# A change to a kernel

A Trainium2 kernel in raw Bass. Each change is traced through the code before it is run; then its result is given, and at the end why.

## The inputs

From the reference program:

~~~python
D_MODEL = 1024
BATCH = 1
SEQ = 256
DEPTH = 1
N_META = 16
D_MIX = D_MODEL
D_HYENA = D_MIX // 2
D_HGRN = D_MIX - D_HYENA
HYENA_ORDER = 2
SHORT_CONV = 3
FILTER_EMB = 33
FILTER_BANDS = (FILTER_EMB - 1) // 2
FILTER_HIDDEN = 64
DECAY_TARGET = 1e-2
FAST_DECAY_PCT = 0.3
SLOW_DECAY_PCT = 1.5
HGRN_HEAD_DIM = 128
HGRN_HEADS = D_HGRN // HGRN_HEAD_DIM
CHUNK = 64
N_GROUPS = 8
EXPERTS_PER_GROUP = 8
N_EXPERTS = N_GROUPS * EXPERTS_PER_GROUP
TOP_K = 2
D_EXPERT = D_MODEL // 2
MOE_BLOCK = 128
D_HYENA_PROJ = (HYENA_ORDER + 1) * D_HYENA
D_HGRN_PROJ = 5 * D_HGRN
D_IN_PROJ = D_HYENA_PROJ + D_HGRN_PROJ
EPS = 1e-6
DEPTH_2 = 2
N_MEM = 256
N_BRANCH = 5
BRANCH_WIDTH = D_MODEL // 2
N_HEADS = 4
HEAD_DIM = BRANCH_WIDTH // N_HEADS
SB_BLOCK = 128
GMLP_BLOCK = 128
GM_GROUPS = 4
CONV_WIDTH = 4
ROPE_BASE = 10000.0
_first_inputs = second_inputs
_narrow_inputs = second_inputs
_drawn_inputs = setup_inputs
def setup_inputs(seed=0):
    out = dict(first_inputs(seed))
    for name, value in second_inputs(seed + 1).items():
        if name != "x":
            out[name + "_2"] = value
    return out
def setup_inputs(seed=0):
    import zlib
    import numpy as np
    out = dict(_drawn_inputs(seed))
    spreads = {}
    factors = {'lb_bwd': 4.615,
     'b_fgate_2': 26.088,
     'hgrn_norm': 3.975,
     'filt_freq': 3.375,
     'hyena_norm': 2.772,
     'norm_ffn': 3.011}
    for name, (base, spread) in spreads.items():
        noise = np.random.default_rng([zlib.crc32(name.encode()), seed]).standard_normal(out[name].shape)
        drawn = base * np.exp(spread * noise) if base else spread * noise
        out[name] = jnp.asarray(drawn.astype(out[name].dtype))
    for name, factor in factors.items():
        out[name] = (out[name] * factor).astype(out[name].dtype)
    return out
~~~

## The kernel

This version passes the check below. Parts that the changes do not touch are left out, as marked.

~~~python
import math
from contextlib import ExitStack
import numpy as np
import concourse.bass as bass
from concourse import mybir
F32 = mybir.dt.float32
I32 = mybir.dt.int32
ALU = mybir.AluOpType
ACT = mybir.ActivationFunctionType
AX = mybir.AxisListType.X
P = 128
D = 1024
KD = D // P
SEQ = 256
META = 16
T = META + SEQ
HALF = D // 2
HY = 3 * HALF // P
# ... lines 19 to 24 left out
NF = T
TW = [P, P, T - 2 * P]
NE, NG, EPG = 64, 8, 8
# ... lines 28 to 31 left out
LAYERS = 2
NH, HD = 4, 128
# ... lines 34 to 49 left out
LEAD, WOVEN, STRIPS = 8, 24, 32
# ... lines 51 to 54 left out
HEAD_SUMS = ((3, 0), (3, 1), (2, 1), (6, 0))
# ... lines 56 to 62 left out
SHARED_W = 28300
class Pack:
    def __init__(self):
        self.parts, self.at, self.n = [], {}, 0
# ... lines 67 to 70 left out
        self.at[name] = (self.n, a.shape[1])
# ... lines 72 to 79 left out
def shape_constants():
# ... lines 81 to 95 left out
    half = HD // 2
# ... lines 97 to 116 left out
    for at, kt, qs in ((0, 0, np.arange(SEQ)), (SEQ, 1, np.arange(P, SEQ))):
# ... lines 118 to 172 left out
class Chain:
    def __init__(self, eng, sem):
        self.eng, self.sem, self.base, self.n = eng, sem, 0, 0
# ... lines 176 to 178 left out
    def link(self, ins):
        self.tick(ins)
        self.eng.wait_ge(self.sem, self.base + self.n)
    def turn(self, i, per, start):
        self.base, self.n = start + i * per, 0
    def end_turn(self, per):
        assert self.n == per, (self.sem, self.n)
class Layout:
    def __init__(self, arena, at=0):
        self.arena, self.at = arena, at
    def take(self, *dims):
        n = int(np.prod(dims))
        v = self.arena[:, self.at:self.at + n]
        self.at += n
        if len(dims) == 2:
            v = v.rearrange("p (a b) -> p a b", b=dims[1])
        elif len(dims) == 3:
            v = v.rearrange("p (a b c) -> p a b c", b=dims[1], c=dims[2])
        return v
def norm_squares(act, src, squares, done):
    act.activation(squares, src, ACT.Square).then_inc(done, 1)
def norm_sum(pe, ones, squares, n, out, done):
    for k in range(n):
        last = pe.matmul(out, ones, squares[:, k, :], start=(k == 0), stop=(k == n - 1))
    last.then_inc(done, 1)
def norm_rstd(act, chain, out, total, width, eps, done):
    chain.link(act.activation(out, total, ACT.Ln, bias=eps, scale=1.0 / width))
    act.activation(out, out, ACT.Exp, scale=-0.5).then_inc(done, 1)
def build_program(nc, d, spot):
    with ExitStack() as ctx:
        named = {}
        def sem(name):
            if name not in named:
                named[name] = nc.alloc_semaphore(name)
            return named[name]
        ring = ctx.enter_context(nc.sbuf_tensor("ring", [P, RING, WSLOT], F32))
        arena = ctx.enter_context(nc.sbuf_tensor("arena", [P, SHARED_W], F32))
        rounds = ctx.enter_context(nc.sbuf_tensor("rounds", [P, 2], I32))
        pos_i = ctx.enter_context(nc.sbuf_tensor("pos_i", [P, SEQ], I32))
        ps = ctx.enter_context(nc.psum_tensor("ps", [P, 8, 512], F32))
# ... lines 219 to 225 left out
        rstd = lay.take(T)
# ... lines 227 to 229 left out
        free_at = lay.at
# ... lines 231 to 233 left out
        def P1(name, i=None, rows=P):
            at, w = spot["first"][name]
            return param1[0:rows, at:at + w] if i is None else param1[0:rows, at + i:at + i + 1]
        ident, ones, eps = C("ident"), C("ones"), C("eps")
# ... lines 238 to 240 left out
        conv = m1.take(HY, T)
# ... lines 242 to 249 left out
        def xr(v):
            return v.rearrange("p a b -> p (a b)")
# ... lines 252 to 298 left out
        ly.at = kept_at
        rt_q, rt_k, rt_v = ly.take(4, SEQ), ly.take(4, SEQ), ly.take(2, HALF)
        ly.at = kept_at + 2 * KD * SEQ
        hn_mem = ly.take(SEQ)
# ... lines 303 to 309 left out
        mem_t0 = kept.take(KD, SEQ)
# ... lines 311 to 359 left out
        def P2(l, name, i=0, rows=P, row=0):
            at, w = spot["layer"][name]
            return param2[row:row + rows, l * w_param2 + at + i:l * w_param2 + at + i + 1]
# ... lines 363 to 380 left out
        def layer_unit(sp, u):
            width = 3072 if any(plan.merge_unit <= u < plan.out_unit for plan in plans) else WSLOT
            sp.dma_start(unit_slot(u)[:, 0:width], d["w_layers"][u, :, 0:width]).then_inc(w3_in[u % RING2], 16)
        def layers_sync(sp):
# ... lines 385 to 388 left out
            for k in range(0, KD, 2):
                sp.wait_ge(sem("x_out"), (LAYERS - 1) * KD + k + 2)
                sp.dma_start(out[:, k:k + 2, :], x_tok[:, k:k + 2, :]).then_inc(sem("out"), 16)
            sp.wait_ge(sem("out"), 16 * KD // 2)
        def layers_pe(pe):
            for plan in plans:
# ... lines 395 to 470 left out
                for hd in range(NH):
# ... lines 472 to 475 left out
                    bank = ps[:, 4 + hd % 2, :]
                    pe.matmul(bank[:, 0:3 * P], C("notbefore"), sb_sp, start=True, stop=False, skip_group_check=True)
                    pe.matmul(bank[:, P:SEQ], ones, sb_sp[:, SEQ:3 * P], start=False, stop=True, skip_group_check=True).then_inc(sem("sr_ps"), 1)
# ... lines 479 to 549 left out
                for hd in range(NH):
# ... lines 551 to 557 left out
                    causal_sum(ps[:, 4 + hd % 2, SEQ:2 * SEQ], lambda kt: ones, ml_w[:, hd % 2, :]).then_inc(sem("mo_ps"), 1)
# ... lines 559 to 570 left out
                for i, src in enumerate((rt_q, rt_q, rt_k, rt_k)):
                    pe.matmul(ps[:, 2 + i, :], C("rot"), xr(src[:, 2 * (i % 2):2 * (i % 2) + 2, :]), start=True, stop=True).then_inc(sem("rr_ps"), 1)
# ... lines 573 to 626 left out
                pe.matmul(ps[:, 2, 0:SEQ], ones, post_sq[:, 0, :], start=True, stop=True).then_inc(sem("ss_post"), 1)
        def layers_act(act):
# ... lines 629 to 631 left out
            for plan in plans:
# ... lines 633 to 635 left out
                def take(name, i, dst, scale=None):
                    j = job(name, i)
                    job_done(act, j)
                    src = ps[:, j % 2, :] if name in ON_TOKENS else ps[:, j % 2, 0:SEQ]
                    if name == "sb_v":
                        scale = pre_col[:, i:i + 1]
                    ins = act.copy(dst, src) if scale is None else act.mul(dst, src, scale)
                    ins.then_inc(sem(f"job_out{j % 2}"), 1)
                def exp_neg(name, i):
                    j = job(name, i)
                    job_done(act, j)
                    act.activation(esig[:, j % 2, :], ps[:, j % 2, 0:SEQ], ACT.Exp, scale=-1.0).then_inc(sem("jexp"), 1)
                if l == 0:
                    for k in range(KD):
                        act.activation(an[:, k, :], x_tok[:, k, :], ACT.Square, scale=P1("norm_final", k)).then_inc(sem("sq_pre"), 1)
                        act.activation(post_sq[:, k, :], x_tok[:, k, :], ACT.Square).then_inc(sem("sq_last"), 1)
                else:
                    for k in range(KD):
                        act.wait_ge(sem("x_out"), (l - 1) * KD + k + 1)
                        act.mul(x_gain[:, k, :], x_tok[:, k, :], P2(l, "norm_pre", k)).then_inc(sem("x_gain"), 1)
                        act.activation(an[:, k, :], x_tok[:, k, :], ACT.Square).then_inc(sem("sq_pre"), 1)
                for dst, name in ((w_if, "w_if"), (gm_ws, "gm_ws")):
                    act.dma_start(xr(dst), d[name][l]).then_inc(sem("in_layer"), 16)
                act.dma_start(xr(gm_rows), d["gm_rows"][l].partition_broadcast(P)).then_inc(sem("in_rows"), 16)
                if l == 0:
                    act.dma_start(late, d["late"]).then_inc(sem("in_late"), 16)
                    act.dma_start(xr(mem_raw), d["mem"]).then_inc(sem("in_mem_again"), 16)
                w("ss_pre", 1, 1)
                norm_rstd(act, lc, rstd[:, 0:SEQ], ps[:, 3, 0:SEQ], D, eps if l else C("eps_squared"), sem("pre_r"))
                if l == 0:
                    norm_rstd(act, lc, esig[:, 0, :], ps[:, 3, SEQ:2 * SEQ], D, eps, sem("final_r"))
                w("col_ps", 1, 1)
                act.copy(pre_col, ps[:, 2, 0:2]).then_inc(sem("pre_col"), 1)
# ... lines 669 to 681 left out
                act.activation(gm_mv[:, :, 1], gm_mv[:, :, 1], ACT.Exp, scale=-0.5).then_inc(sem("gm_r"), 1)
                for i in range(4):
                    take("sb_k", i, sb_k[:, i, :])
                def sb_softplus(hd):
                    w("sz_ps", NH, hd + 1)
                    act.copy(sb_z[:, hd % 2, :], ps[:, 2 + hd % 2, 0:3 * P]).then_inc(sem("sb_zc"), 1)
# ... lines 688 to 692 left out
                    act.activation(sb_sp, sb_sp, ACT.Ln, bias=ones[:, 0:1]).then_inc(sem("sb_ln"), 1)
# ... lines 694 to 697 left out
                for hd in range(NH):
# ... lines 699 to 702 left out
                    act.activation(sb_w, sb_w, ACT.Exp).then_inc(sem("sb_e"), 1)
# ... lines 704 to 718 left out
                for hd in range(NH):
                    take("ml_q", hd, wide[:, hd, 3:3 + SEQ])
                    w("xt_ps", NH, hd + 1)
                    act.copy(xr(xa_t[:, hd % 2]), ps[:, 4 + hd % 2, :]).then_inc(sem("xa_t"), 1)
# ... lines 723 to 726 left out
                act.activation(wide_flat, ml_qk, ACT.Exp, scale=-1.0).then_inc(sem("ml_qke"), 1)
# ... lines 728 to 730 left out
                act.activation(wide_flat, wide_flat, ACT.Exp, scale=-1.0).then_inc(sem("ml_qks"), 1)
# ... lines 732 to 734 left out
                act.activation(ml_g[0:4, 2, :], ml_g[0:4, 2, :], ACT.Ln, bias=ones[0:4, 0:1]).then_inc(sem("mg_l"), 1)
                take("ml_v", 1, ml_v[:, 1, :])
                for i in range(4):
                    j = job("ml_o", i)
                    job_done(act, j)
                    act.activation(ml_o[:, i, :], ps[:, j % 2, 0:SEQ], ACT.Exp, scale=-1.0).then_inc(sem(f"job_out{j % 2}"), 1)
                w("mg_r", 2, 2)
                act.activation(ml_rows[0:4, SEQ:2 * SEQ], ml_rows[0:4, SEQ:2 * SEQ], ACT.Exp).then_inc(sem("mg_e"), 1)
                w("mc_ps", 1, 1)
                act.copy(ml_col, ps[:, 3, 0:8]).then_inc(sem("ml_col"), 1)
                def ml_decays(hd):
                    w("ml_dx", 2 * NH, 2 * hd + 2)
                    act.activation(ml_w[:, hd % 2, :], ml_w[:, hd % 2, :], ACT.Exp).then_inc(sem("ml_de"), 1)
                    if hd >= 2:
                        w("ml_h", NH, hd - 1)
                    act.copy(ml_exm[:, hd % 2, :], ps[:, 2 + 4 * (hd % 2), SEQ:2 * SEQ]).then_inc(sem("ml_exm"), 1)
# ... lines 751 to 754 left out
                for hd in range(NH):
# ... lines 756 to 760 left out
                    act.activation(hn_sq[:, hd, :], ml_q[:, hd, :], ACT.Square).then_inc(sem("mlh_sq"), 1)
                def head_rstd(tag, at):
                    w(f"{tag}_var", 1, 1)
                    link(act.activation(xr(hn_r), ps[:, at:at + 2, :].rearrange("p a b -> p (a b)"), ACT.Ln, bias=eps))
                    act.activation(xr(hn_r), xr(hn_r), ACT.Exp, scale=-0.5).then_inc(sem(f"{tag}_r"), 1)
# ... lines 766 to 771 left out
                act.activation(xr(gm_u), xr(gm_u), ACT.Gelu_apprx_tanh).then_inc(sem("gm_gelu"), 1)
                act.preload_act_table_set(LN_EXP)
                for hd in range(NH):
# ... lines 775 to 777 left out
                    act.activation(hn_sq[:, hd, :], rt_q[:, hd, :], ACT.Square).then_inc(sem("rth_sq"), 1)
                for p in range(PAIRS):
# ... lines 780 to 786 left out
                    act.activation(esig[:, p % 2, :], ps[:, j % 2, 0:SEQ], ACT.Exp, scale=-1.0).then_inc(sem(f"job_out{j % 2}"), 1)
                    if p == 1:
                        head_rstd("rth", 2)
                for i in range(KD):
                    j = plan.out_at + i
                    job_done(act, j)
                    act.activation(post_sq[:, i, :], ps[:, j % 2, 0:SEQ], ACT.Square).then_inc(sem("post_sq"), 1)
                    act.copy(post[:, i, :], ps[:, j % 2, 0:SEQ]).then_inc(sem(f"job_out{j % 2}"), 1)
                w("ss_post", 1, 1)
                norm_rstd(act, lc, rstd[:, 0:SEQ], ps[:, 2, 0:SEQ], D, eps, sem("post_r"))
        def layers_dve(dve):
# ... lines 798 to 800 left out
            for plan in plans:
# ... lines 802 to 816 left out
                if l == 0:
                    for k in range(KD):
                        dve.tensor_scalar(x_gain[:, k, :], x_tok[:, k, :], P1("norm_final", k), P2(l, "norm_pre", k), ALU.mult, ALU.mult).then_inc(sem("x_gain"), 1)
# ... lines 820 to 831 left out
                if l == 0:
                    dve.scalar_tensor_tensor(an[:, 0, :], post_sq[:, 0, :], EPS, an[:, 0, :], ALU.mult, ALU.add).then_inc(sem("pre_sum"), 1)
                w("pre_r", 1, 1)
                for k in range(KD):
                    dve.tensor_tensor(an[:, k, :], x_gain[:, k, :], rstd[:, 0:SEQ], ALU.mult).then_inc(sem("pre_n"), 1)
                link(dve.tensor_scalar(keyneg, C("keymask"), BIG, -BIG, ALU.mult, ALU.add))
                if l:
                    dve.wait_ge(sem("in_mem_again"), 16)
                    for k in range(KD):
                        dve.scalar_tensor_tensor(mem_t[:, k, :], mem_raw[:, k, :], P2(l, "mem_norm", k), hn_mem, ALU.mult, ALU.mult).then_inc(sem("mem_n"), 1)
                else:
                    dve.wait_ge(sem("final_r"), 1)
                    for k in range(KD):
                        dve.scalar_tensor_tensor(x_tok[:, k, :], x_tok[:, k, :], P1("norm_final", k), esig[:, 0, :], ALU.mult, ALU.mult).then_inc(sem("x_kept"), 1)
# ... lines 846 to 938 left out
                dve.tensor_scalar(g1, ps[FG:FG + 4, 2, 0:SEQ], P2(l, "b_f", rows=4, row=FG), None, ALU.add).then_inc(sem("mg_x"), 1)
# ... lines 940 to 973 left out
                def head_scale(src, tag, y, done):
                    w(f"{tag}_r", 1, 1)
                    link(dve.tensor_tensor(xr(src), xr(src), xr(hn_r), ALU.mult))
                    dve.tensor_tensor(xr(y), xr(y), xr(src), ALU.mult).then_inc(sem(done), 1)
# ... lines 978 to 1004 left out
                for p in range(PAIRS):
# ... lines 1006 to 1020 left out
                    if p == 1:
# ... lines 1022 to 1025 left out
                        dve.tensor_tensor(xr(y_all[:, 2]), xr(y_all[:, 2]), xr(gm_u), ALU.mult).then_inc(sem("gm_y"), 1)
# ... lines 1027 to 1034 left out
                for k in range(0, KD, 2):
                    tick(dve.scalar_tensor_tensor(post[:, k, :], post[:, k, :], P2(l, "norm_post", k), rstd[:, 0:SEQ], ALU.mult, ALU.mult))
                    link(dve.scalar_tensor_tensor(post[:, k + 1, :], post[:, k + 1, :], P2(l, "norm_post", k + 1), rstd[:, 0:SEQ], ALU.mult, ALU.mult))
                    for i in (k, k + 1):
                        dve.tensor_tensor(x_tok[:, i, :], x_tok[:, i, :], post[:, i, :], ALU.add).then_inc(sem("x_out"), 1)
                w("x_out", KD, KD)
        spectra = m1.take(3, 4, HALF)
        assert m1.at <= SHARED_W, m1.at
        m4 = Layout(filt.rearrange("p a b c -> p (a b c)"))
        zt = m4.take(3, HALF)
        yf = m4.take(3, 2, HALF)
        prod = m4.take(2, HALF)
        assert m4.at <= 3 * 4 * HALF
        m5 = Layout(ring[:, RING - 3, :])
# ... lines 1049 to 1053 left out
        assert m5.at <= WSLOT
        vt = [m1.take(HALF) for _ in range(NCH - 1)] + [m4.take(HALF)]
        assert m1.at <= SHARED_W and m4.at <= 3 * 4 * HALF
        head_sq, hyena_sq = (spectra[:, i, 0:2, :].rearrange("p a b -> p (a b)").rearrange("p (a b) -> p a b", b=SEQ) for i in range(2))
        def strip_of(n):
            return 4 * UNIT_ORDER[n // 4] + n % 4
        def late_evacuated(eng, n):
            eng.wait_ge(sem("late_out"), n - WOVEN + 1 if n < WOVEN + 4 else 4 + 2 * (n - WOVEN - 3))
        e1 = Layout(arena, free_at)
        xn = e1.take(2, D)
        logits = e1.take(2, NG + NE)
        pick = e1.take(2, NE)
        slot_of = e1.take(2, NE)
        chosen = e1.take(2, NE)
        small = e1.take(24, 16)
        onehot = e1.take(2, P)
        weighted = e1.take(2, P)
        xg = e1.take(KD, P)
        back = e1.take(SEQ)
        gate_e = e1.take(FE)
# ... lines 1074 to 1085 stand in the diff
        block = block_one.enter_context(nc.Block())
        def job_evacuated(eng, j):
            eng.wait_ge(sem(f"strip_out{j % 2}"), j // 2 + 1)
        def strip_at(j):
            return ps[:, j % 2, 0:T]
        @block.sync
        def _(sp):
            sp.dma_start(xr(h), d["h"]).then_inc(sem("in_h"), 16)
            sp.dma_start(const, d["const"]).then_inc(sem("in_const"), 16)
            sp.dma_start(param1, d["param1"]).then_inc(sem("in_param1"), 16)
            sp.dma_start(feat[0:33, 0:T], d["features"][0:33, 0:T]).then_inc(sem("in_feat"), 16)
            sp.dma_start(fw1[0:33, :], d["filt_w1"]).then_inc(sem("in_feat"), 16)
            sp.dma_start(fw2[0:64, :], d["filt_w2"]).then_inc(sem("in_feat"), 16)
            for u, unit in enumerate(UNIT_ORDER):
                if u >= 3:
                    sp.wait_ge(sem("strip"), 4 * (u - 2))
                sp.dma_start(ring[:, SLOT1[u % 3], :], d["w_first"][unit]).then_inc(sem(f"w1_in{u % 3}"), 16)
                if u == 0:
                    sp.dma_start(fw3[0:64, :, :], d["filt_w3"].rearrange("k (a b) -> k a b", b=HALF)).then_inc(sem("in_w3"), 16)
                    sp.dma_start(xr(window), d["features"][:, T:T + 3 * HALF]).then_inc(sem("in_w3"), 16)
                if u == 1:
                    sp.dma_start(pos_i[:, :], d["positions"].partition_broadcast(P)).then_inc(sem("in_pos"), 16)
                    for l in range(LAYERS):
                        sp.dma_start(param2[:, l * w_param2:(l + 1) * w_param2], d["param2"][l]).then_inc(sem("in_param2"), 16)
                    sp.dma_start(four.rearrange("p a b c -> p (a b c)"), d["fourier"]).then_inc(sem("in_four"), 16)
            def expert_unit(v, g, free):
                s = (v + 2) % RING
                sp.wait_ge(sem("unit_free"), free + v + 1)
                src = d["w_experts"][bass.ds(g * 12 + v, 1), :, :].rearrange("a p n -> (a p) n")
# ... lines 1115 to 1120 stand in the diff
                expert_unit(v, 0, 0)
            sp.wait_ge(sem("rounds"), 1)
            n_rounds = sp.value_load(rounds[0:1, 0:1], min_val=1, max_val=SEQ // CAP)
            with sp.Fori(1, n_rounds * NGRP) as it:
                g = sp.snap(it % NGRP)
                for v in range(12):
                    expert_unit(v, g, it * 12)
            for u in range(RING2):
                sp.wait_ge(sem("unit_free"), n_rounds * (NGRP * 12) + (SLOT2[u] - 2) % RING + 1)
                layer_unit(sp, u)
        @block.tensor
        def _(pe):
# ... lines 1133 to 1136 left out
            def strip(n):
                w = weights(n)
                if n < WOVEN:
                    if n >= 2:
                        job_evacuated(pe, n - 2)
                    out = strip_at(n)
                else:
                    if n > WOVEN:
# ... lines 1145 to 1151 left out
            norm_sum(pe, ones, a, KD, ps[:, 3, 0:T], sem("ss_mix"))
# ... lines 1153 to 1163 left out
            for tt in range(3):
# ... lines 1165 to 1187 left out
            def conv_stage(n):
# ... lines 1189 to 1197 left out
                elif k < 4:
                    ft = k - 1
                    pe.wait_ge(sem("zt"), 3 * (o + 1))
                    if 3 * o + ft >= 1:
                        pe.wait_ge(sem("yf"), 3 * o + ft)
# ... lines 1203 to 1207 left out
                else:
                    c = k - 4
                    pe.wait_ge(sem("yf"), 3 * (o + 1))
# ... lines 1211 to 1230 left out
            def head_sum(hd):
                bank, half = HEAD_SUMS[hd]
                pe.wait_ge(sem("sq_head"), hd + 1)
                pe.matmul(ps[:, bank, half * SEQ:(half + 1) * SEQ], ones, head_sq[:, hd, :], start=True, stop=True).then_inc(sem("ss_head"), 1)
            def between(it, i):
                kind, n = BETWEEN[2 * it + i]
                if kind == "conv":
# ... lines 1238 to 1242 left out
            def mixed(k):
                return conv[:, k, META:T] if k < 4 else hg[:, k - 4, META:T]
            for it in range(2 * NH):
# ... lines 1246 to 1254 left out
                for c in range(NCH):
                    last = pe.matmul(ps[0:CHH, 6, c * CHH:(c + 1) * CHH], f_kk[:, b, c * CHH:(c + 1) * CHH],
                                     f_q[:, b, c * CHH:(c + 1) * CHH], start=(c == 0), stop=(c == NCH - 1), skip_group_check=True)
                last.then_inc(sem("scores_ps"), 1)
                for i in range(NCH - 1):
                    c = i + bwd
                    last = pe.transpose(ps[0:CHH, 7, i * P:(i + 1) * P], f_kk[:, b, c * CHH:(c + 1) * CHH], ident)
# ... lines 1262 to 1264 left out
                if it >= 1:
                    pe.wait_ge(sem("state"), it)
                for i in range(NCH - 1):
                    c = i + bwd
                    last = pe.matmul(ps[:, 0, i * P:(i + 1) * P], kd_t[0:CHH, i, :], vt[c][0:CHH, hd * P:(hd + 1) * P],
                                     start=(i == 0), stop=(i == NCH - 2), skip_group_check=True)
                last.then_inc(sem("state_ps"), 1)
                between(it, 1)
                if it == 2 * NH - 1:
# ... lines 1274 to 1279 stand in the diff
                    pe.wait_ge(sem("head"), hd)
                for c in range(NCH):
                    last = pe.matmul(ps[:, out, c * CHH:(c + 1) * CHH], vt[c][0:CHH, hd * P:(hd + 1) * P],
                                     sc_m[0:CHH, b, c * CHH:(c + 1) * CHH], start=(c == 0 and not bwd), stop=False, skip_group_check=True)
                    if c != (NCH - 1 if bwd else 0):
                        i = c if bwd else c - 1
                        last = pe.matmul(ps[:, out, c * CHH:(c + 1) * CHH], states[:, b, i * P:(i + 1) * P],
                                         f_q[:, b, c * CHH:(c + 1) * CHH], start=False, stop=False, skip_group_check=True)
                last.then_inc(sem("scan_ps"), 1)
# ... lines 1289 to 1293 left out
            pe.wait_ge(sem("mixed_hy"), 4)
            pe.wait_ge(sem("mixed_hg"), NH - 1)
            for n in range(4):
                for k in range(KD - 1):
                    pe.matmul(ps[:, 4 + n // 2, n % 2 * SEQ:(n % 2 + 1) * SEQ], w_out[n][:, k, :], mixed(k),
                              start=(k == 0 and n % 2 == 0), stop=False, skip_group_check=True)
                if n == 0:
                    head_sum(NH - 1)
            pe.wait_ge(sem("mixed_hg"), NH)
            pe.sem_inc(sem("unit_free"), 4)
# ... lines 1304 to 1335 stand in the diff
            pe.matmul(ps[:, 7, 2 * NE:3 * NE], ones, chosen[:, 0, :], start=True, stop=False)
            pe.matmul(ps[:, 7, 2 * NE:3 * NE], ones, chosen[:, 1, :], start=False, stop=True).then_inc(sem("slots_ps"), 1)
            def expert_group(it, mem_job=None):
                pe.wait_ge(sem("onehot"), it + 1)
                for k in range(KD):
                    for tt in range(2):
                        last = pe.matmul(ps[:, 4 + k // 4, (k % 4) * P:(k % 4 + 1) * P], xn[:, tt, k * P:(k + 1) * P],
                                         onehot[:, tt, :], start=(tt == 0), stop=(tt == 1))
                last.then_inc(sem("gather_ps"), 1)
                for tt in range(2):
                    last = pe.transpose(ps[:, 7, tt * P:(tt + 1) * P], weighted[:, tt, :], ident)
                last.then_inc(sem("back_ps"), 1)
                pe.wait_ge(sem("xg"), 2 * it + 2)
                for v in range(8):
# ... lines 1350 to 1356 left out
                    last.then_inc(sem("unit_free"), 1)
                    if v == 3 and mem_job is not None:
                        pe.wait_ge(sem("in_mem_w"), 32)
                        pe.wait_ge(sem("mem_t0"), KD)
                        t = mem_w[mem_job // NH].rearrange("p (s k m) -> p s k m", s=4, k=KD)
                        for k in range(KD):
                            if mem_job < NH:
                                last = pe.matmul(ps[:, 6, 0:SEQ], t[:, mem_job, k, :], mem_t0[:, k, :], start=(k == 0), stop=(k == KD - 1))
                            else:
                                m = mem_job - NH
                                last = pe.matmul(ps[:, 6, :], mem_t0[:, k, m * P:(m + 1) * P], t[:, :, k, :], start=(k == 0), stop=(k == KD - 1))
# ... lines 1368 to 1371 left out
                for c in range(FE // P):
                    last = pe.transpose(ps[:, 6, c * P:(c + 1) * P], mid[:, c * P:(c + 1) * P], ident)
                last.then_inc(sem("mid_ps"), 1)
                pe.wait_ge(sem("mid_t"), it + 1)
                for v in range(8, 12):
                    s = (v + 2) % RING
                    pe.wait_ge(sem(f"w2_in{s}"), it * 32 + (v // RING + 1) * 16)
                    w = ring[:, s, :].rearrange("p (e n) -> p e n", n=D)
# ... lines 1380 to 1383 left out
                    last.then_inc(sem("unit_free"), 1)
# ... lines 1385 to 1396 left out
        def _(act):
            ac = Chain(act, sem("act_chain"))
            act.preload_act_table_set(LN_EXP)
            act.wait_ge(sem("in_h"), 16)
            norm_squares(act, xr(h), xr(a), sem("sq_mix"))
            act.wait_ge(sem("in_const"), 16)
            act.wait_ge(sem("ss_mix"), 1)
            norm_rstd(act, ac, rstd, ps[:, 3, 0:T], D, eps, sem("rstd_mix"))
            act.wait_ge(sem("hid_arg"), 1)
            act.activation(hid[0:64, :], hid[0:64, :], ACT.Sin).then_inc(sem("hid_act"), 1)
            def log_forget(it):
                hd, bwd, b = it // 2, it % 2, it % 2
                act.activation(f_rel[:, b, :], hg[:, 4 + 4 * bwd + hd, :], ACT.Ln, bias=lb[:, bwd, 0, hd:hd + 1],
                               scale=lb[:, bwd, 1, hd:hd + 1]).then_inc(sem("log_f"), 1)
            def scan_exp(it):
                b = it % 2
                act.wait_ge(sem("cum"), it + 1)
                act.activation(f_q[:, b, :], f_rel[:, b, :], ACT.Exp).then_inc(sem("scan_exp"), 1)
                act.activation(f_kk[:, b, :], f_rel[:, b, :], ACT.Exp, scale=-1.0).then_inc(sem("scan_exp"), 1)
                act.activation(decay[:, b, :], decay[:, b, :], ACT.Exp).then_inc(sem("scan_exp"), 1)
            for n in range(WOVEN + 1):
# ... lines 1418 to 1421 left out
                if n == 20:
                    act.wait_ge(sem("strip_out0"), 7)
# ... lines 1424 to 1426 left out
                if n == LEAD:
                    for i in range(12):
                        o, part, ft = i // 6, i // 3 % 2, i % 3
                        act.wait_ge(sem("spectrum_ps"), i + 1)
                        act.copy(spectra[0:TW[ft], ft, 2 * o + part, :], ps[0:TW[ft], 4 + i % 4, :]).then_inc(sem("spectrum"), 1)
                    act.wait_ge(sem("rope_arg"), 1)
                    act.activation(xr(rope), xr(rope), ACT.Sin).then_inc(sem("rope"), 1)
                    act.preload_act_table_set(LN_EXP)
                    act.wait_ge(sem("lb_diff"), 1)
                    act.activation(lb[:, :, 0, :], lb[:, :, 0, :], ACT.Exp).then_inc(sem("lb_exp"), 1)
                act.wait_ge(sem("strip"), n + 1)
                if n == WOVEN:
                    act.wait_ge(sem("convolved"), 5)
                    act.copy(padded[:, j % 4, 1:T + 1], ps[:, 3, 0:T]).then_inc(sem("late_out"), 1)
                elif j < HY:
# ... lines 1442 to 1445 left out
                    act.copy(padded[:, j % 4, 1:T + 1], strip_at(n)).then_inc(sem(f"strip_out{n % 2}"), 1)
                elif 24 <= j < 28:
                    act.copy(hg[:, j - HY, :], strip_at(n)).then_inc(sem(f"strip_out{n % 2}"), 1)
                else:
                    act.activation(sig[:, n % 2, :], strip_at(n), ACT.Exp, scale=-1.0).then_inc(sem("strip_exp"), 1)
            for c in range(NCH):
                act.wait_ge(sem("vt_ps"), c + 1)
                act.copy(vt[c][0:CHH, :], ps[0:CHH, 6 + c % 2, :]).then_inc(sem("vt"), 1)
            def head_squares(hd):
                act.wait_ge(sem("head"), hd + 1)
                act.activation(head_sq[:, hd, :], hg[:, 4 + hd, META:T], ACT.Square).then_inc(sem("sq_head"), 1)
            def head_rstd(hd):
                act.wait_ge(sem("ss_head"), hd + 1)
                bank, half = HEAD_SUMS[hd]
                norm_rstd(act, ac, head_sq[:, hd, :], ps[:, bank, half * SEQ:(half + 1) * SEQ], P, eps, sem("rstd_head"))
            def between(it, i):
# ... lines 1462 to 1466 left out
                if j < HY:
                    act.wait_ge(sem("convolved"), j - 3)
                    act.copy(padded[:, j % 4, 1:T + 1], ps[:, 3, 0:T]).then_inc(sem("late_out"), 1)
                else:
# ... lines 1471 to 1473 left out
                    act.activation(sig[:, c % 2, :], ps[:, 3, 0:T], ACT.Exp, scale=-1.0).then_inc(sem("late_out"), 1)
                    act.copy(hg[:, 16 + c, :], ps[:, 3, 0:T]).then_inc(sem("late_out"), 1)
            act.wait_ge(sem("strip_out0"), WOVEN // 2)
            act.wait_ge(sem("strip_out1"), WOVEN // 2)
            for it in range(2 * NH):
                if it < 2 * NH - 1:
                    log_forget(it + 1)
                act.wait_ge(sem("keys_ps"), it + 1)
                if it >= 1:
                    act.wait_ge(sem("state_ps"), it)
                act.copy(xr(kd_t[0:CHH]), ps[0:CHH, 7, 0:(NCH - 1) * P]).then_inc(sem("keys_t"), 1)
                between(it, 0)
                if it < 2 * NH - 1:
# ... lines 1487 to 1492 stand in the diff
                    head_rstd(1)
                    act.wait_ge(sem("z"), 12)
                    act.activation(hyena_sq, conv[:, 0:4, META:T], ACT.Square).then_inc(sem("sq_hy"), 1)
                between(it, 1)
            act.wait_ge(sem("ss_head"), 3)
            act.wait_ge(sem("ss_hy"), 1)
            norm_rstd(act, ac, rstd[:, 0:SEQ], ps[:, 2, 0:SEQ], HALF, eps, sem("rstd_hy"))
            head_rstd(2)
            head_squares(NH - 1)
# ... lines 1502 to 1524 stand in the diff
                act.wait_ge(sem("unit_free"), it * 12 + 6 + 4)
                act.activation(gate_e, ps[:, 0, :], ACT.Exp, scale=-1.0).then_inc(sem("gate_exp"), 1)
                if mem_job is not None:
                    act.wait_ge(sem("mem_ps"), mem_job + 1)
                    if mem_job < NH:
                        act.copy(mem_k0[:, mem_job, :], ps[:, 6, 0:SEQ]).then_inc(sem("mem_kv"), 1)
                    else:
                        act.copy(mem_v0[:, mem_job - NH, :], ps[:, 6, :]).then_inc(sem("mem_kv"), 1)
                act.wait_ge(sem("mid_ps"), it + 1)
                act.copy(xr(mid_t), ps[:, 6, :]).then_inc(sem("mid_t"), 1)
# ... lines 1535 to 1541 left out
        def _(dve):
# ... lines 1543 to 1546 left out
            def short_conv(j):
                if j < LEAD:
                    job_evacuated(dve, j)
                else:
                    late_evacuated(dve, WOVEN + j - LEAD)
                src = padded[:, j % 4, :]
                y = conv[:, j, :]
                link(dve.tensor_scalar(y, src[:, 0:T], P1("conv_w", j), P1("conv_b", j), ALU.mult, ALU.add))
                link(dve.scalar_tensor_tensor(y, src[:, 1:T + 1], P1("conv_w", HY + j), y, ALU.mult, ALU.add))
                dve.scalar_tensor_tensor(y, src[:, 2:T + 2], P1("conv_w", 2 * HY + j), y, ALU.mult, ALU.add).then_inc(sem("convolved"), 1)
# ... lines 1557 to 1562 left out
            for k in range(KD):
                dve.scalar_tensor_tensor(a[:, k, :], h[:, k, :], P1("norm_mix", k), rstd, ALU.mult, ALU.mult).then_inc(sem("normed_mix"), 1)
            for i in range(2):
                dve.wait_ge(sem("hid"), i + 1)
                ph, wr = hid[0:64, :], wrap[0:64, :]
                link(dve.tensor_scalar(ph, ps[0:64, 2, 0:T], P1(f"filt_b{i + 1}", rows=64), P1("filt_freq", rows=64), ALU.add, ALU.mult))
# ... lines 1569 to 1577 left out
            for tt in range(3):
                for c in range(4):
                    dve.wait_ge(sem("filt_ps"), n + 1)
                    dve.tensor_tensor(filt[0:TW[tt], tt, c, :], ps[0:TW[tt], 4 + n % 4, :], window[0:TW[tt], tt, :], ALU.mult).then_inc(sem("filt"), 1)
# ... lines 1582 to 1615 left out
            def conv_stage(n):
                o, k = n // 8, n % 8
                if k == 0:
                    for tt in range(3):
                        dve.wait_ge(sem("zt_ps"), 3 * o + tt + 1)
                        dve.tensor_copy(zt[0:TW[tt], tt, :], ps[0:TW[tt], TURN_BANK[tt], :]).then_inc(sem("zt"), 1)
                elif k < 4:
# ... lines 1623 to 1638 left out
                    dve.tensor_tensor(ys, ys, t2, ALU.add).then_inc(sem("yf"), 1)
                    dve.wait_ge(sem("yf"), n + 1)
                else:
# ... lines 1642 to 1646 left out
                    dve.tensor_tensor(z, z, conv[:, 4 * (o + 1) + c, :], ALU.mult).then_inc(sem("z"), 1)
# ... lines 1648 to 1709 left out
            for it in range(2 * NH):
# ... lines 1711 to 1725 left out
                for n, i in enumerate(chunks):
# ... lines 1727 to 1741 left out
            dve.wait_ge(sem("gate"), NH)
            dve.wait_ge(sem("z"), 12)
            dve.wait_ge(sem("rstd_hy"), 1)
            for c in range(4):
                dve.scalar_tensor_tensor(conv[:, c, META:T], conv[:, c, META:T], P1("hyena_norm", c), rstd[:, 0:SEQ], ALU.mult, ALU.mult).then_inc(sem("mixed_hy"), 1)
            save_head(2 * NH - 1)
            head_scale(2)
            head_scale(NH - 1)
            for c in range(KD):
# ... lines 1751 to 1765 stand in the diff
                return v.to_broadcast([P, 2, n])
            def first_max(values, best, hot, t1):
                link(dve.tensor_reduce(best, values, AX, ALU.max))
                link(dve.tensor_tensor(t1, values, bc(best, 8), ALU.is_ge))
                link(dve.scalar_tensor_tensor(t1, t1, -64.0, eight, ALU.mult, ALU.add))
                link(dve.tensor_reduce(first, t1, AX, ALU.min))
                link(dve.tensor_tensor(hot, t1, bc(first, 8), ALU.is_equal))
            eight = C("eight").unsqueeze(1).to_broadcast([P, 2, 8])
            g_hot, e_sel, e1_hot, e2_hot, t1 = sm(3), sm(4), sm(5), sm(6), sm(8)
# ... lines 1775 to 1781 stand in the diff
            link(dve.tensor_tensor(pick.rearrange("p t (g e) -> p t g e", g=NG), le.rearrange("p t (g e) -> p t g e", g=NG),
                                   g_hot.unsqueeze(3).to_broadcast([P, 2, NG, EPG]), ALU.mult))
            for tt in range(2):
                (link if tt else tick)(dve.tensor_reduce(e_sel[:, tt, :], pick[:, tt, :].rearrange("p (g e) -> p e g", g=NG), AX, ALU.add))
            first_max(e_sel, e1_max, e1_hot, t1)
            link(dve.scalar_tensor_tensor(e_sel, e1_hot, -BIG, e_sel, ALU.mult, ALU.add))
            first_max(e_sel, e2_max, e2_hot, t1)
            dve.tensor_tensor(second, e2_max, e1_max, ALU.subtract).then_inc(sem("route_arg"), 1)
            def spread(out, per_expert):
                for tt in range(2):
                    ins = dve.tensor_tensor(out[:, tt, :].rearrange("p (g e) -> p g e", g=NG), g_hot[:, tt, :].unsqueeze(2).to_broadcast([P, NG, EPG]),
                                            per_expert[:, tt, :].unsqueeze(1).to_broadcast([P, NG, EPG]), ALU.mult)
                    (link if tt else tick)(ins)
# ... lines 1795 to 1801 stand in the diff
            link(dve.reciprocal(w1, w1))
            link(dve.tensor_tensor(w2, w1, second, ALU.mult))
            link(dve.tensor_tensor(e1_hot, e1_hot, bc(w1, 8), ALU.mult))
            link(dve.tensor_tensor(e2_hot, e2_hot, bc(w2, 8), ALU.mult))
            link(dve.tensor_tensor(e1_hot, e1_hot, e2_hot, ALU.add))
            spread(pick, e1_hot)
            dve.wait_ge(sem("slots_ps"), 1)
            link(dve.scalar_tensor_tensor(xr(slot_of), ps[:, 7, 0:2 * NE], 1.0, xr(chosen), ALU.add, ALU.mult))
            link(dve.tensor_scalar(xr(slot_of), xr(slot_of), -1.0, None, ALU.add))
            link(dve.tensor_reduce(first[:, 0, :], ps[:, 7, 2 * NE:3 * NE], AX, ALU.max))
# ... lines 1812 to 1819 left out
            with dve.Fori(0, n_rounds) as r:
                with dve.Fori(0, NGRP) as g:
                    it = dve.snap(r * NGRP + g)
                    mc.turn(it, per, 0)
                    for tt in range(2):
                        mc.tick(dve.tensor_tensor(onehot[:, tt, :].rearrange("p (e s) -> p e s", e=GRP), slots,
                                                  slot_of[:, tt, bass.ds(g * GRP, GRP)].unsqueeze(2).to_broadcast([P, GRP, CAP]), ALU.is_equal))
                    dve.wait_ge(mc.sem, mc.base + mc.n)
                    for tt in range(2):
                        ins = dve.tensor_tensor(weighted[:, tt, :].rearrange("p (e s) -> p e s", e=GRP), onehot[:, tt, :].rearrange("p (e s) -> p e s", e=GRP),
                                                pick[:, tt, bass.ds(g * GRP, GRP)].unsqueeze(2).to_broadcast([P, GRP, CAP]), ALU.mult)
                    ins.then_inc(sem("onehot"), 1)
                    dve.wait_ge(sem("gather_ps"), it + 1)
                    for j in range(2):
                        dve.tensor_copy(xr(xg[:, 4 * j:4 * j + 4, :]), ps[:, 4 + j, :]).then_inc(sem("xg"), 1)
# ... lines 1835 to 1839 left out
                    dve.wait_ge(sem("unit_free"), it * 12 + 6 + 8)
                    dve.tensor_tensor(mid, gate_e, ps[:, 1, :], ALU.mult).then_inc(sem("mid"), 1)
                    dve.wait_ge(sem("unit_free"), it * 12 + 6 + 12)
                    for half in range(2):
                        dve.tensor_copy(y_slot[:, half * 512:(half + 1) * 512], ps[:, 2 + half, :]).then_inc(sem("y_slot"), 1)
# ... lines 1845 to 1851 left out
                dve.tensor_scalar(xr(slot_of), xr(slot_of), -float(CAP), None, ALU.add).then_inc(sem("round_end"), 1)
# ... lines 1853 to 1884 left out
def layout(a):
# ... lines 1886 to 1893 left out
    router = np.concatenate([a["w_router_group"][0], a["w_router_expert"][0].reshape(D, NE)], axis=1)
# ... lines 1895 to 1949 left out
~~~

## The check

Each version is built for the chip and then run in the instruction-level simulator with its race detector on. The run must end, and the outputs must be finite and agree with the reference within bounds. A version can fail by a data race, a semaphore race, a deadlock, NaN or inf, wrong values, a read of memory that it has not written, or a refusal by the build. The simulator fills memory that was never written with NaN and refuses most reads of bytes that still belong to an earlier tile.

## Change 1, to the kernel above

~~~diff
--- before.py
+++ after.py
@@ -1074,12 +1074,16 @@
         mid = e1.take(FE)
         mid_t = e1.take(FE // P, P)
         y_slot = e1.take(D)
-        router = Layout(arena, e1.at - KD * (NG + NE)).take(KD, NG + NE)
+        router = Layout(arena, free_at).take(KD, NG + NE)
+        assert KD * (NG + NE) <= 3 * NF
+        tok_col = rstd[:, SEQ:SEQ + 2]
         assert e1.at == free_at + EXPERT_W, e1.at - free_at
         mem_w_at = SHARED_W - 2 * WSLOT
         assert kept_end <= mem_w_at
         mem_w = [arena[:, mem_w_at + i * WSLOT:mem_w_at + (i + 1) * WSLOT] for i in range(2)]
-        mem_sq = xr(conv[:, 4:HY, :])[:, 0:KD * SEQ].rearrange("p (a b) -> p a b", b=SEQ)
+        mem_first = spectra[:, 2, :, :].rearrange("p a b -> p (a b)").rearrange("p (a b) -> p a b", b=SEQ)
+        mem_sq = [spectra[:, i, 2:4, :].rearrange("p a b -> p (a b)").rearrange("p (a b) -> p a b", b=SEQ) for i in range(2)]
+        out_sq = xr(conv[:, 4:HY, :])[:, 0:KD * SEQ].rearrange("p (a b) -> p a b", b=SEQ)
         x_tok = h[:, :, META:T]
         an = a[:, :, 0:SEQ]
         block_one = ExitStack()
@@ -1115,6 +1119,7 @@
                 sp.dma_start(ring[:, s, :], src).then_inc(sem(f"w2_in{s}"), 16)
             for v in range(4):
                 expert_unit(v, 0, 0)
+            sp.wait_ge(sem("mem_t0"), KD)
             for i in range(2):
                 sp.dma_start(mem_w[i], d["w_mem"][i]).then_inc(sem("in_mem_w"), 16)
             for v in range(4, 12):
@@ -1274,6 +1279,10 @@
                     pe.wait_ge(sem("sq_hy"), 1)
                     norm_sum(pe, ones, hyena_sq, 4, ps[:, 2, 0:SEQ], sem("ss_hy"))
                     head_sum(2)
+                    pe.wait_ge(sem("sq_mem"), 2)
+                    for k in range(KD):
+                        last = pe.matmul(ps[:, 7, 0:SEQ], ones, mem_sq[k // 4][:, k % 4, :], start=(k == 0), stop=(k == KD - 1))
+                    last.then_inc(sem("ss_mem"), 1)
                 pe.wait_ge(sem("scores"), it + 1)
                 pe.wait_ge(sem("state"), it + 1)
                 if hd >= 1 and not bwd:
@@ -1304,32 +1313,42 @@
             for n in range(4):
                 pe.matmul(ps[:, 4 + n // 2, n % 2 * SEQ:(n % 2 + 1) * SEQ], w_out[n][:, KD - 1, :], mixed(KD - 1),
                           start=False, stop=(n % 2 == 1), skip_group_check=True).then_inc(sem("strip"), 1)
+            def route(c):
+                pe.wait_ge(sem("gained"), c + 1)
+                for tt in range(2):
+                    last = pe.matmul(ps[:, 2, tt * (NG + NE):(tt + 1) * (NG + NE)], an[:, c, tt * P:(tt + 1) * P], router[:, c, :],
+                                     start=(c == 0 and tt == 0), stop=(c == KD - 1), skip_group_check=True)
+                if c == KD - 1:
+                    last.then_inc(sem("logits_ps"), 1)
+                for tt in range(2):
+                    last = pe.transpose(ps[:, (3, 6, 4, 5)[c // 4 * 2 + tt], c % 4 * P:(c % 4 + 1) * P], an[:, c, tt * P:(tt + 1) * P], ident)
+                    if c % 4 == 3:
+                        last.then_inc(sem("xn_ps"), 1)
+                pe.wait_ge(sem("sq_ffn"), c + 1)
+                for tt in range(2):
+                    last = pe.matmul(ps[:, 7, tt:tt + 1], out_sq[:, c, tt * P:(tt + 1) * P], ones[:, 0:1],
+                                     start=(c == 0 and tt == 0), stop=(c == KD - 1), skip_group_check=True)
+                if c == KD - 1:
+                    last.then_inc(sem("ss_ffn"), 1)
             for n in range(4, KD):
                 if n >= 6:
                     job_evacuated(pe, WOVEN + n - 2)
                 for k in range(KD):
                     last = pe.matmul(ps[:, n % 2, 0:SEQ], w_out[n][:, k, :], mixed(k), start=(k == 0), stop=(k == KD - 1))
                 last.then_inc(sem("strip"), 1)
-            pe.wait_ge(sem("sq_mem"), 1)
-            norm_sum(pe, ones, mem_sq, KD, ps[:, 4, 0:SEQ], sem("ss_mem"))
-            pe.wait_ge(sem("sq_ffn"), 1)
-            pe.sem_inc(sem("unit_free"), 2)
-            norm_sum(pe, ones, a[:, :, 0:SEQ], KD, ps[:, 2, 0:SEQ], sem("ss_ffn"))
-            pe.wait_ge(sem("normed_ffn"), KD)
-            pe.wait_ge(sem("in_router"), 16)
-            for tt in range(2):
-                for k in range(KD):
-                    last = pe.matmul(ps[:, 7, tt * (NG + NE):(tt + 1) * (NG + NE)], a[:, k, tt * P:(tt + 1) * P], router[:, k, :],
-                                     start=(k == 0), stop=(k == KD - 1))
-            last.then_inc(sem("logits_ps"), 1)
-            n = 0
-            for tt in range(2):
-                for k in range(KD):
-                    if n >= 4:
-                        pe.wait_ge(sem("xn"), n - 3)
-                    pe.transpose(ps[:, 3 + n % 4, 0:P], a[:, k, tt * P:(tt + 1) * P], ident).then_inc(sem("xn_ps"), 1)
-                    n += 1
+                if n == 5:
+                    pe.wait_ge(sem("in_router"), 16)
+                    pe.wait_ge(sem("rstd_mem"), 1)
+                    for c in range(4):
+                        route(c)
+                if n == 6:
+                    route(4)
+                if n == 7:
+                    for c in range(5, KD):
+                        route(c)
+                    pe.sem_inc(sem("unit_free"), 2)
             pe.wait_ge(sem("chosen"), 1)
+            pe.wait_ge(sem("tok_col"), 1)
             pe.matmul(ps[:, 7, 0:NE], C("before"), chosen[:, 0, :], start=True, stop=True)
             pe.matmul(ps[:, 7, NE:2 * NE], ones, chosen[:, 0, :], start=True, stop=False)
             pe.matmul(ps[:, 7, NE:2 * NE], C("before"), chosen[:, 1, :], start=False, stop=True)
@@ -1487,6 +1506,13 @@
                     scan_exp(it + 1)
                 if it in (2, 4, 6):
                     head_squares(it // 2 - 1)
+                if it == 4:
+                    act.wait_ge(sem("yf"), 6)
+                    act.dma_start(xr(mem_first), d["mem"]).then_inc(sem("in_mem"), 16)
+                    act.dma_start(xr(router), d["router"]).then_inc(sem("in_router"), 16)
+                if it >= 6:
+                    act.wait_ge(sem("in_mem"), 16)
+                    act.activation(mem_sq[it - 6], mem_first[:, 4 * (it - 6):4 * (it - 5), :], ACT.Square).then_inc(sem("sq_mem"), 1)
                 if it == 6:
                     act.wait_ge(sem("ss_head"), 2)
                     head_rstd(0)
@@ -1502,23 +1528,22 @@
             head_rstd(NH - 1)
             act.wait_ge(sem("mixed_hg"), NH)
             act.wait_ge(sem("mixed_hy"), NH)
-            act.dma_start(xr(mem_t0), d["mem"]).then_inc(sem("in_mem"), 16)
-            act.wait_ge(sem("in_mem"), 16)
-            norm_squares(act, mem_t0, mem_sq, sem("sq_mem"))
-            act.wait_ge(sem("strip_out0"), 16)
-            act.wait_ge(sem("strip_out1"), 16)
-            act.dma_start(xr(router), d["router"]).then_inc(sem("in_router"), 16)
-            norm_squares(act, x_tok, an, sem("sq_ffn"))
             act.wait_ge(sem("ss_mem"), 1)
-            norm_rstd(act, ac, hn_mem, ps[:, 4, 0:SEQ], D, eps, sem("rstd_mem"))
+            norm_rstd(act, ac, hn_mem, ps[:, 7, 0:SEQ], D, eps, sem("rstd_mem"))
+            for c in range(KD):
+                job_evacuated(act, WOVEN + c)
+                act.activation(out_sq[:, c, :], x_tok[:, c, :], ACT.Square).then_inc(sem("sq_ffn"), 1)
             act.wait_ge(sem("ss_ffn"), 1)
-            norm_rstd(act, ac, rstd[:, 0:SEQ], ps[:, 2, 0:SEQ], D, eps, sem("rstd_ffn"))
-            for n in range(2 * KD):
+            norm_rstd(act, ac, tok_col, ps[:, 7, 0:2], D, eps, sem("tok_col"))
+            act.wait_ge(sem("tok_col"), 1)
+            for n, bank in enumerate((3, 6, 4, 5)):
+                tt, half = n % 2, n // 2
                 act.wait_ge(sem("xn_ps"), n + 1)
-                act.copy(xn[:, n // KD, (n % KD) * P:(n % KD + 1) * P], ps[:, 3 + n % 4, 0:P]).then_inc(sem("xn"), 1)
+                act.activation(xn[:, tt, half * 512:(half + 1) * 512], ps[:, bank, :], ACT.Copy, scale=tok_col[:, tt:tt + 1]).then_inc(sem("xn"), 1)
             act.wait_ge(sem("route_arg"), 1)
-            act.activation(small[:, 4:6, 0:8], small[:, 4:6, 0:8], ACT.Exp).then_inc(sem("route_exp"), 1)
-            act.activation(small[:, 14:16, 0:1], small[:, 14:16, 0:1], ACT.Exp).then_inc(sem("route_exp"), 1)
+            for tt in range(2):
+                act.activation(small[:, 4 + tt, 0:8], small[:, 4 + tt, 0:8], ACT.Exp, scale=tok_col[:, tt:tt + 1]).then_inc(sem("route_exp"), 1)
+                act.activation(small[:, 14 + tt, 0:1], small[:, 14 + tt, 0:1], ACT.Exp, scale=tok_col[:, tt:tt + 1]).then_inc(sem("route_exp"), 1)
             def expert_group(it, mem_job=None):
                 act.wait_ge(sem("back_ps"), it + 1)
                 act.copy(back, ps[:, 7, 0:SEQ]).then_inc(sem("back"), 1)
@@ -1751,15 +1776,15 @@
                 dve.wait_ge(sem("strip"), STRIPS + ((c | 1) if c < 4 else c) + 1)
                 out = ps[:, 4 + c // 2, c % 2 * SEQ:(c % 2 + 1) * SEQ] if c < 4 else ps[:, c % 2, 0:SEQ]
                 dve.tensor_tensor(h[:, c, META:T], h[:, c, META:T], out, ALU.add).then_inc(sem(f"strip_out{c % 2}"), 1)
-            dve.wait_ge(sem("ss_ffn"), 1)
-            dve.wait_ge(sem("rstd_ffn"), 1)
-            for k in range(KD):
-                dve.scalar_tensor_tensor(an[:, k, :], x_tok[:, k, :], P1("norm_ffn", k), rstd[:, 0:SEQ], ALU.mult, ALU.mult).then_inc(sem("normed_ffn"), 1)
-            dve.wait_ge(sem("rstd_mem"), 1)
-            dve.wait_ge(sem("in_mem"), 16)
-            dve.wait_ge(sem("in_param2"), 16 * LAYERS)
-            for k in range(KD):
-                dve.scalar_tensor_tensor(mem_t0[:, k, :], mem_t0[:, k, :], P2(0, "mem_norm", k), hn_mem, ALU.mult, ALU.mult).then_inc(sem("mem_t0"), 1)
+                job_evacuated(dve, WOVEN + c)
+                dve.tensor_scalar(an[:, c, :], x_tok[:, c, :], P1("norm_ffn", c), None, ALU.mult).then_inc(sem("gained"), 1)
+                if c == 3:
+                    dve.wait_ge(sem("rstd_mem"), 1)
+                    dve.wait_ge(sem("in_mem"), 16)
+                    dve.wait_ge(sem("in_param2"), 16 * LAYERS)
+                if 3 <= c < 7:
+                    for k in (2 * c - 6, 2 * c - 5):
+                        dve.scalar_tensor_tensor(mem_t0[:, k, :], mem_first[:, k, :], P2(0, "mem_norm", k), hn_mem, ALU.mult, ALU.mult).then_inc(sem("mem_t0"), 1)
             def sm(i, n=8):
                 return small[:, 2 * i:2 * i + 2, 0:n]
             def bc(v, n):
@@ -1775,7 +1800,7 @@
             g_max, e1_max, e2_max, second, first, total, top = (sm(i, 1) for i in (0, 1, 9, 7, 10, 11, 3))
             total, w1, w2 = small[:, 22:24, 0:1], small[:, 22:24, 1:2], small[:, 22:24, 2:3]
             dve.wait_ge(sem("logits_ps"), 1)
-            link(dve.tensor_copy(xr(logits), ps[:, 7, 0:2 * (NG + NE)]))
+            link(dve.tensor_copy(xr(logits), ps[:, 2, 0:2 * (NG + NE)]))
             lg, le = logits[:, :, 0:NG], logits[:, :, NG:NG + NE]
             first_max(lg, g_max, g_hot, t1)
             link(dve.tensor_tensor(sm(2), lg, bc(g_max, 8), ALU.subtract))
@@ -1795,7 +1820,7 @@
             link(dve.tensor_tensor(t1, e1_hot, e2_hot, ALU.add))
             spread(chosen, t1)
             dve.nop().then_inc(sem("chosen"), 1)
-            dve.wait_ge(sem("route_exp"), 2)
+            dve.wait_ge(sem("route_exp"), 4)
             link(dve.tensor_reduce(total, sm(2), AX, ALU.add))
             link(dve.tensor_scalar(w1, second, 1.0, None, ALU.add))
             link(dve.tensor_tensor(w1, w1, total, ALU.mult))
~~~

### Trace

1. The diff in order.
- Views: `router` moves to `free_at`; `tok_col` = `rstd` columns 256:258; `mem_first` = spectra[2]; `mem_sq` = spectra[0..1], rows 2:4; `out_sq` takes the old `conv[:, 4:HY]` bytes.
- SP: waits `mem_t0` 8 before `mem_w`.
- PE at it 7: memory sum into bank 7, `ss_mem`.
- PE `route(c)`: logits in bank 2, transposes in banks 3, 6, 4, 5, token square sums in bank 7; the second `sem_inc` moves; `tok_col` is waited.
- ACT in the scan: loads `mem_first` and `router` at it 4, squares at its 6 and 7.
- ACT afterwards: `hn_mem`, `out_sq`, `tok_col`, four wide `xn` writes, four exps.
- DVE: `gained`, `mem_t0` inside the evacuation loop, logits from bank 2, `route_exp` 4.

2. Shapes. spectra is [3][4][512]. spectra[2] holds 2048 = 8*256 values. Each `mem_sq[i]` holds 2*512 = 4*256. `head_sq` and `hyena_sq` use rows 0:2 of indices 0 and 1, so all four views are disjoint. `router` holds 8*72 = 576, below 3*272 = 816.

3. Is spectra still live when memory arrives? Its order-1 half is rows 2:4. ACT waits `yf` 6 = 3 per order * 2, incremented by the final DVE add of each frequency tile, so every spectrum multiply precedes the DMA. The squares follow on ACT after `in_mem` 16. Closed.

4. Can `act.wait_ge(sem("yf"), 6)` at it 4 hang? `scan_exp(5)` is issued before it, so PE can finish it 4, including `between(4, 1)`, and DVE can get as far as `between(4, 1)`. The `BETWEEN` table is left out. ACT already waits `z` 12 at it 6; z needs four more stages after the sixth yf, at one stage per slot. If the last stage sits no later than slot 14, stage 11 sits no later than slot 10, at the head of PE's it 5. A hang is not shown, though the exact slot is unseen.

5. PE at it 7 waits `sq_mem` 2. ACT makes square 0 at it 6 and square 1 at it 7, before its `between(7, 1)`. Bank 7 columns 0:256 held the key transposes; ACT copied them to `kd_t`, which the state matmuls consume. The exact `keys_t` wait is left out, but those matmuls need it. The sum's k=0 start clears the bank, and k=7 signals `ss_mem`.

6. Bank 7 next: ACT's Ln reads it, and `rstd_mem` follows from the Exp. PE waits `rstd_mem` 1 before route(0). There c=0, tt=0 starts and clears the whole bank; tt=1 finds its bit clear and overwrites; c=1..7 accumulate. The Trainium skill page on PSUM states this rule for disjoint columns sharing a bank. Bank 2 works identically, with columns 0:72 and 72:144.

7. Do transposes disturb accumulators? c=0..3 go to banks 3 and 6, c=4..7 to banks 4 and 5; logits and sums are in 2 and 7. Banks 4 and 5 held strips 0..3, whose reads by DVE end before `gained` 4, and route(4) waits 5. Banks 3, 6 and 2 held head and hyena sums, which ACT read before `rstd_mem`. No clear crosses a live group.

8. PE/DVE cycle for the output strips. After n=0..3 `strip` is 36, so DVE handles c=0..3; c=0 waits 34. n=4 gives 37 and n=5 gives 38, then route(0..3) needs `gained` 1..4, all incremented before DVE waits `rstd_mem`. n=6 waits job 28: `strip_out0` 15, the c=4 evacuation. route(4) wants `gained` 5. n=7 waits job 29, then gives `strip` 40, so c=7 and route(7) can complete. ACT's job 24 waits `strip_out0` 13, and job 31 waits `strip_out1` 16. The counts match.

9. `unit_free` += 2 is a bare `sem_inc`, which by the PSUM page is no completion signal on its own. route(7) has waited `gained` 8, and DVE evacuated strip 7 from a completed matmul, so the `w_out` slots are finished. Closed by `pe.wait_ge(sem("gained"), c + 1)`.

10. `mem_t0`: c=3,4,5,6 produce pairs 0-1, 2-3, 4-5, 6-7, eight increments. It waits `rstd_mem`, `in_mem` and `in_param2`. SP waits all eight before `mem_w` may cover spectra; PE's reads of `mem_sq` precede through `ss_mem` → `rstd_mem`. PE needs `mem_w` and units 4..11 only in the expert groups, so SP's wait closes no cycle. `mem_t0` was already loaded once the mixed inputs were ready, with strips still running, so its bytes do not hold `mixed`. The address of `hn_mem` relative to spectra is left out; the printed terms give no overlap.

11. Does `xn` overwrite `router`? `xn` starts at `free_at` too. ACT writes it after `tok_col`, which needs `ss_ffn`, the final matmul of route(7), issued after the last router read. The tensor-engine page says matmuls complete in program order. The same wait protects `out_sq` and the mixed inputs. DVE writes `logits` after `logits_ps`, by when out_sq chunks 0..6 have been read; chunk 7 is still live. With the twelve NF rows before `conv`, `out_sq[7]` begins 3264+1088+1792 = 6144 past `free_at`, while logits through small end at 2960. That order of takes is left out but fits the new assert.

12. `xn` order: n=0..3 maps to (tt, half) = (0,0), (1,0), (0,1), (1,1) in banks 3, 6, 4, 5, matching `(3, 6, 4, 5)[c // 4 * 2 + tt]`. `xn_ps` reaches 1, 2 at c=3 and 3, 4 at c=7. Would a consumer wait for the former 16 increments of `xn`? The printed group waits only `onehot` before it reads `xn`, and `onehot` follows `route_exp` 4, issued on ACT after the four `xn` writes. The tail of PE's code is left out; no such wait is printed.

13. Values. The token square sum uses `ones[:, 0:1]` with tokens as output partitions, giving [128, 2]. Scaling raw logits by a positive token factor keeps every maximum. The differences from the maximum are scaled inside Exp by `tok_col`, both for group rows 4, 5 and rows 14, 15. `xn` = gain*x*rstd, as before. Each `tok_col` operand is a legal [P,1] pointer.

14. Bank 7 again: slot matmuls wait `chosen` and `tok_col`, so ACT's read is over; DVE's logits read in bank 2 is linked before. Expert gathers into banks 4 and 5 follow `onehot`, hence ACT's reads of them.

15. Weighing: no fault follows from printed lines. The riskiest access is `xn` over `router`, closed by `act.wait_ge(sem("ss_ffn"), 1)`. The remaining doubts are the unseen `BETWEEN` slots behind `yf` 6 and any unseen `xn` count; either would show as a hang. The forecast is a pass.

Verdict before the run: it passes the check (chance of passing: 77 in 100).

### Result

The version passed the check. It also gave the right result on a Trainium2 chip.

## Why change 1 passed

A near version failed with a data race:

~~~text
RaceCondition: Single-core race (core 0)
WRITE(ring) without proper synchronization with prior op READ(ring) which is PE instruction #677, but this WRITE is only synchronized with PE instructions through #670. The current op is SDMA packets on HWDGE queue of SP (qSPDynamicHW) engines 0,1,2,3,4,5,6,7,8,9,10,11,12,13,14,15 (#29 on engine 0).
Prior Instruction I-1128 :  PE Matmult wait:S[strip_out1]>=15 out=[dt.float32@ps_set+512:[[4096, 128], [1, 256]]] in=[dt.float32@arena_set+10906:[[28300, 128], [1, 256]], dt.float32@ring_set+7168:[[24576, 128], [1, 128]]] start_tensor_calc=True stop_tensor_calc=False tile_size=(128, 128) tile_position=(0, 0) 
[cut]
~~~

From that version to this one:

~~~diff
--- before.py
+++ after.py
@@ -1345,7 +1345,7 @@
                     route(4)
                 if n == 7:
-                    pe.sem_inc(sem("unit_free"), 2)
                     for c in range(5, KD):
                         route(c)
+                    pe.sem_inc(sem("unit_free"), 2)
             pe.wait_ge(sem("chosen"), 1)
             pe.wait_ge(sem("tok_col"), 1)
~~~

The place that could most easily break is the release of the ring slots holding `w_out`. `pe.sem_inc(sem("unit_free"), 2)` is a bare increment. The Trainium skill's PSUM page says a sequencer-only instruction can fire while an earlier matmul is still in flight.

The near version put it directly after the `n == 7` matmuls, before `route(5)`. Its message names a DMA WRITE(ring) on the SP queue, synchronized with PE only through #670, against a READ(ring) by #677. That matmul waits `S[strip_out1]>=15`, writes `ps_set+512` and has start True. It is the `k == 0` matmul of n = 7, because `job_evacuated(pe, 29)` gives 29 // 2 + 1 = 15. The gated load is likely the next `expert_unit` into that slot.

In the passing version the increment follows `route(7)`, whose `pe.wait_ge(sem("gained"), c + 1)` waits for 8. DVE makes that increment only after waiting `strip` at 32 + 7 + 1 = 40, which the last n = 7 matmul raises on completion. So every `w_out` read has finished before `unit_free` rises by these 2. The rule comes from the skill page, the missing order from the message and the closing wait from the code.

The trace in hindsight. The forecast was right. Step 9 decided it: the bare `sem_inc` is no completion signal, and `gained` 8 closes it. The recount agrees: `strip_out1` 15 for job 29, `strip` 40 for c = 7 and `small` ending at 2960; `out_sq[7]` is at 3264 + 1088 + 1792 = 6144, since twelve NF rows precede `conv`. Step 4 rested on left-out `BETWEEN` slots, step 5 on an unseen `keys_t` wait, step 10 on the unseen address of `hn_mem`, step 11 on an unseen order of takes, and step 12 on unseen waits for `xn`. The simulator pass settles these for the checker: no hang and no reported overlap. The chip run gave the right result.

To carry over. When a bare PE `sem_inc` frees weight slots for a DMA, check that PE has first drained or waited on something that follows the completion of the last matmul reading them. Moving the increment across such a wait changes what it proves.
